# A change to a kernel

A Trainium2 kernel in raw Bass. Each change is traced through the code before it is run; then its result is given, and at the end why.

## The inputs

From the reference program:

~~~python
D_MODEL = 2048
BATCH = 1
SEQ = 256
DEPTH = 1
EPS = 1e-6
CHUNK = 128
A_GROUPS = 8
A_WIDTH = 1024
A_GROUP_DIM = A_WIDTH // A_GROUPS
B_WIDTH = 1024
SHORT_CONV = 3
ATTN_HEADS = 8
ATTN_HEAD_DIM = 128
C_WIDTH = ATTN_HEADS * ATTN_HEAD_DIM
IDX_HEADS = 16
IDX_HEAD_DIM = 64
TOPK_MAX = 256
Q_BLOCK = 128
NUM_BUCKETS = 32
MAX_DISTANCE = 128
NEG_INF = -1e30
SECTION_SIZES = (
    A_WIDTH, A_WIDTH, A_WIDTH,
    B_WIDTH, B_WIDTH, B_WIDTH, B_WIDTH,
    C_WIDTH, C_WIDTH, C_WIDTH, C_WIDTH,
    IDX_HEADS * IDX_HEAD_DIM, IDX_HEAD_DIM, IDX_HEADS,
    D_MODEL, D_MODEL, D_MODEL,
)
IN_COLS = 18512
kernel_name = "hybrid_gated_sgu_shortconv_dsa"
_drawn_inputs = setup_inputs
def setup_inputs(seed: int = 0) -> dict:
    key = jax.random.key(seed)
    ks = jax.random.split(key, 14)
    f32 = jnp.float32
    nrm = lambda k, shape, s: jax.random.normal(k, shape, f32) * s
    return {
        "x": nrm(ks[0], (BATCH, SEQ, D_MODEL), 1.0),
        "norm_g": 1.0 + nrm(ks[1], (DEPTH, D_MODEL), 0.02),
        "w_in": nrm(ks[2], (DEPTH, D_MODEL, IN_COLS), D_MODEL ** -0.5),
        "a_ws": nrm(ks[3], (DEPTH, A_GROUPS, CHUNK, CHUNK), CHUNK ** -0.5),
        "a_b": 1.0 + nrm(ks[4], (DEPTH, A_GROUPS, CHUNK), 0.1),
        "b_conv": nrm(ks[5], (DEPTH, SHORT_CONV, B_WIDTH), SHORT_CONV ** -0.5),
        "p_a": nrm(ks[6], (DEPTH, A_WIDTH, D_MODEL), A_WIDTH ** -0.5),
        "p_b": nrm(ks[7], (DEPTH, B_WIDTH, D_MODEL), B_WIDTH ** -0.5),
        "p_c": nrm(ks[8], (DEPTH, C_WIDTH, D_MODEL), C_WIDTH ** -0.5),
        "w_o": nrm(ks[9], (DEPTH, D_MODEL, D_MODEL), D_MODEL ** -0.5),
        "rel_bias": nrm(ks[10], (NUM_BUCKETS, ATTN_HEADS), 0.5),
        "final_g": 1.0 + nrm(ks[11], (D_MODEL,), 0.02),
    }
def setup_inputs(seed=0):
    import zlib
    import numpy as np
    out = dict(_drawn_inputs(seed))
    spreads = {}
    factors = {'norm_g': 3.01, 'final_g': 8.444, 'a_b': 5.079, 'rel_bias': 4.338}
    for name, (base, spread) in spreads.items():
        noise = np.random.default_rng([zlib.crc32(name.encode()), seed]).standard_normal(out[name].shape)
        drawn = base * np.exp(spread * noise) if base else spread * noise
        out[name] = __import__('jax').numpy.asarray(drawn.astype(out[name].dtype))
    for name, factor in factors.items():
        out[name] = (out[name] * factor).astype(out[name].dtype)
    return out
~~~

## The kernel

This version passes the check below. Parts that the changes do not touch are left out, as marked.

~~~python
from contextlib import ExitStack
import concourse.bass as bass
from concourse import mybir
F32 = mybir.dt.float32
F32R = mybir.dt.float32r
ACT = mybir.ActivationFunctionType
ALU = mybir.AluOpType
AX_X = mybir.AxisListType.X
P = 128
SEQ = 256
D = 2048
T = SEQ // P
KD = D // P
WIDTH = 1024
KW = WIDTH // P
HEADS = 8
IDX_HEADS = 16
IDX_DIM = 64
TOPK = 64
BUCKETS = 32
MAX_DISTANCE = 128
TAPS = 3
EPS = 1e-6
NEG = -1e30
TAKEN = -3e38
SCALE = float(P) ** -0.5
N = 512
RING = 4
KS = 2
SUB = KD // KS
SUBP = KW // KS
A_U, A_V, A_Z = 0, 1024, 2048
B_G, B_C, B_X, B_Z = 3072, 4096, 5120, 6144
C_Q, C_K, C_V, C_Z = 7168, 8192, 9216, 10240
I_Q, I_K = 11264, 12288
G_A, G_B, G_C = 12368, 14416, 16464
IKW = IDX_DIM + IDX_HEADS
# ... lines 38 to 52 left out
SUBO = SUBP0 + 4 * 3 * SUBP
SUBS = SUBO + 4 * SUB
CH1, CH2, CH3, CH4, CH5, CH6, CH7, CHP, CHO = 1, 5, 13, 15, 19, 27, 35, 37, 49
Q, K, V, BG, BX, BZ = 0, 2, 4, 6, 8, 10
EARLY = 12
CZ, IQ, BC, AZ, YB, AU, AV, GB, GC, GA = 0, 2, 2, 2, 2, 4, 6, 6, 10, 14
KEEP = 18
def trunk(nc, x, norm_g, w_in, a_ws, a_b, b_conv, p_a, p_b, p_c, w_o, rel_bias, final_g,
          identity, flip, buckets, out):
    table_dram = nc.dram_tensor("bias_table", (HEADS, N), F32).ap()
# ... lines 63 to 65 left out
    x_v = x[0].rearrange("(t p) d -> p t d", p=P)
    out_v = out[0].rearrange("(t p) d -> p t d", p=P)
    with ExitStack() as ctx:
        def sb(name, shape, dt=F32):
            return ctx.enter_context(nc.sbuf_tensor(name, shape, dt))
        def sem(name):
            return ctx.enter_context(nc.semaphore(name))
        raw = sb("raw", [P, RING, KS * N])
        wh = sb("wh", [P, RING, KS * N], F32R)
        wl = sb("wl", [P, RING, KS * N], F32R)
        hh = sb("hh", [P, KD, SEQ], F32R)
        hl = sb("hl", [P, KD, SEQ], F32R)
        guard = nc.sbuf_tensor("early", [P, T, EARLY * N], F32)
        early = guard.__enter__()
# ... lines 80 to 82 left out
        keep = sb("keep", [P, T, KEEP * N])
        ws_t = sb("ws_t", [P, KW, P])
        ident = sb("ident", [P, P])
        ik_t = sb("ik_t", [P, SEQ])
        iw = sb("iw", [P, T, IDX_HEADS])
        ab_t = sb("ab_t", [P, KW])
        conv_t = sb("conv_t", [P, TAPS, KW])
        stats = sb("stats", [P, 48])
        psum = ctx.enter_context(nc.psum_tensor("psum", [P, 8, N], F32))
        acc = [psum[:, t] for t in range(T)]
        bank = [psum[:, 2 + i] for i in range(6)]
        acc_p = [[psum[:, T * b + t] for t in range(T)] for b in range(3)]
        bank_m = [psum[:, 6 + i] for i in range(2)]
        def section(buf, slot, n=2):
            return buf[:, :, slot * N:(slot + n) * N]
        def chunk(buf, slot, t):
            return buf[:, t, bass.ds(slot * N, N)]
        def block(buf, slot, i):
            return buf[:, :, bass.ds(slot * N + i * P, P)]
        def blk(ap):
            return ap.rearrange("p (a c) -> p a c", c=P)
        x_s = section(keep, 4, 4)
        g_all = keep[:, 0, 8 * N:12 * N]
        xn = section(keep, 12, 4)
        ws_s = early[:, 0, 0:KW * P]
        small = early[:, 0, 2048:2048 + P]
        onehot = early[0:BUCKETS, 0, 2560:2560 + N]
        rel = early[0:BUCKETS, 0, 3072:3072 + HEADS]
        table = early[0:HEADS, 0, 3584:3584 + N]
        flip_s = early[:, 0, 4096:4096 + P]
        ik_s = early[:, 0, 4608:4608 + T * P]
        bias_rev = keep[:, 1, 8 * N:12 * N]
        bias = keep[:, 0, 8 * N:12 * N].rearrange("p (h s) -> p h s", h=HEADS)
        bias_m = keep[:, 0, 12 * N:18 * N].rearrange("p (h s) -> p h s", h=HEADS)
# ... lines 117 to 133 left out
        x_o = section(keep, 2, 4)
        fg_all = keep[:, 0, 10 * N:14 * N]
        y_out = section(keep, 14, 4)
        ssq = stats[:, 24:32].rearrange("p (t c) -> p t c", t=T)
        var, root, inv, tmp2 = stats[:, 32:34], stats[:, 34:36], stats[:, 36:38], stats[:, 38:40]
        x_loaded = [sem(f"x_loaded{t}") for t in range(T)]
        g_loaded = sem("g_loaded")
        small_loaded = sem("small_loaded")
        raw_loaded = [sem(f"raw_loaded{s}") for s in range(RING)]
        high_split = sem("high_split")
        low_split = sem("low_split")
        sub_used = sem("sub_used")
        tile0_done = sem("tile0_done")
        evac = [sem(f"evac{t}") for t in range(T)]
        sq_done, var_done, root_done = sem("sq_done"), sem("var_done"), sem("root_done")
        norm_step = sem("norm_step")
        xn_ready, xt_done, hh_ready, hl_ready = sem("xn_ready"), sem("xt_done"), sem("hh_ready"), sem("hl_ready")
        ikw_ready, ikt_done, ikt_ready = sem("ikw_ready"), sem("ikt_done"), sem("ikt_ready")
        small_done, small_ready, ws_masked = sem("small_done"), sem("small_ready"), sem("ws_masked")
        table_done, table_ready, table_stored = sem("table_done"), sem("table_ready"), sem("table_stored")
        bias_loaded, bias_done, bias_ready = sem("bias_loaded"), sem("bias_done"), sem("bias_ready")
# ... lines 155 to 165 left out
        mt_done, mh_ready, ml_ready = sem("mt_done"), sem("mh_ready"), sem("ml_ready")
        xo_loaded, fg_loaded, ssq_ready = sem("xo_loaded"), sem("fg_loaded"), sem("ssq_ready")
        xo_ready = [sem(f"xo_ready{t}") for t in range(T)]
        xg_ready, inv_ready, stored = sem("xg_ready"), sem("inv_ready"), sem("stored")
        y_ready = [sem(f"y_ready{t}") for t in range(T)]
        block_ = ctx.enter_context(nc.Block())
        @block_.sync
        def _(sp):
            for t in range(T):
                sp.dma_start(x_s[:, t], x_v[:, t]).then_inc(x_loaded[t], 16)
                if t == 0:
                    sp.dma_start(g_all, norm_g.to_broadcast([P, D])).then_inc(g_loaded, 16)
            for n in range(2):
                sp.dma_start(raw[:, n, 0:KW * IKW].rearrange("p (k c) -> p k c", k=KW),
                             w_in_v[:, n * KW:(n + 1) * KW, I_K:I_K + IKW]).then_inc(raw_loaded[n], 16)
            def load(n, slot, k0, weights, col):
                sp.wait_ge(low_split, n - RING + 1)
                sp.dma_start(raw[:, slot].rearrange("p (k c) -> p k c", k=KS),
                             weights[:, k0:k0 + KS, bass.ds(col, N)]).then_inc(raw_loaded[slot], 16)
            for g in range(2):
                sp.dma_start(raw[:, 2 + g].rearrange("p (k c) -> p k c", k=KS),
                             w_in_v[:, KS * g:KS * g + KS, C_Z:C_Z + N]).then_inc(raw_loaded[2 + g], 16)
            for g in range(2, SUB):
                load(SUB1 + g, (SUB1 + g) % RING, KS * g, w_in_v, C_Z)
            for g in range(SUB):
                load(SUB1 + SUB + g, (SUB1 + g) % RING, KS * g, w_in_v, C_Z + N)
            first = SUB1 + 2 * SUB
            for col, count in PHASE1[1:] + PHASE2 + PHASE3 + PHASE4 + PHASE5 + PHASE6 + PHASE7:
                with sp.Fori(0, count) as c:
                    for g in range(SUB):
                        load(first + SUB * c + g, (SUB1 + g) % RING, KS * g, w_in_v, col + N * c)
                first += SUB * count
            with sp.Fori(0, 4) as j:
                for b in range(3):
                    for g in range(SUBP):
                        n = SUBP * b + g
                        load(SUBP0 + 3 * SUBP * j + n, (SUB1 + n) % RING, KS * g, p_v[b], N * j)
            sp.wait_ge(yt_done, 8)
            sp.wait_ge(yl_ready, 12)
            sp.dma_start(x_o, x_v).then_inc(xo_loaded, 16)
            with sp.Fori(0, 4) as j:
                for g in range(SUB):
                    load(SUBO + SUB * j + g, (SUB1 + g) % RING, KS * g, w_o_v, N * j)
            sp.wait_ge(merge_ready, 4 * T)
            sp.dma_start(fg_all, final_g.unsqueeze(0).to_broadcast([P, D])).then_inc(fg_loaded, 16)
            for i in range(2 * T):
                t, half = i % T, slice((i // T) * WIDTH, (i // T + 1) * WIDTH)
                sp.wait_ge(y_ready[t], i // T + 1)
                sp.dma_start(out_v[:, t, half], y_out[:, t, half]).then_inc(stored, 16)
            sp.wait_ge(stored, 16 * 2 * T)
        @block_.gpsimd
        def _(pool):
            pool.dma_start(ident[:], identity).then_inc(small_loaded, 16)
            pool.dma_start(flip_s, flip).then_inc(small_loaded, 16)
            pool.dma_start(onehot, buckets).then_inc(small_loaded, 16)
            pool.dma_start(rel, rel_bias).then_inc(small_loaded, 16)
            pool.dma_start(small[0:KW], a_b[0]).then_inc(small_loaded, 16)
            pool.dma_start(small[KW:KW + TAPS * KW], b_conv[0].rearrange("r (k c) -> (r k) c", c=P)).then_inc(small_loaded, 16)
            pool.dma_start(ws_s.rearrange("p (g s) -> p g s", g=KW), a_ws[0].rearrange("g t s -> t g s")).then_inc(small_loaded, 16)
            pool.wait_ge(table_ready, 1)
            pool.dma_start(table_dram, table).then_inc(table_stored, 16)
            pool.wait_ge(table_stored, 16)
            pool.wait_ge(hl_ready, 2 * KD // 4)
            pool.dma_start(bias_rev.rearrange("p (h s) -> p h s", h=HEADS),
                           bass.AP(table_dram.tensor, 0, [[1, P], [N, HEADS], [1, SEQ]])).then_inc(bias_loaded, 16)
            pool.wait_ge(small_ready, 4)
            pool.affine_select(out=ws_t[:], in_=ws_t[:], compare_op=ALU.is_ge, fill=0.0, base=0,
                               pattern=[[0, KW], [1, P]], channel_multiplier=-1).then_inc(ws_masked, 1)
            pool.wait_ge(score_step, 1 + 4 * HEADS)
            for i, c in enumerate((0, SEQ)):
                pool.affine_select(out=score[:, c:c + P], in_=score[:, c:c + P], compare_op=ALU.is_ge, fill=NEG,
                                   base=0, pattern=[[-1, P]], channel_multiplier=1).then_inc(score_masked, 1)
            pool.wait_ge(mask_ready, 1)
            for c in (0, SEQ):
                pool.affine_select(out=mask[:, c:c + P], in_=mask[:, c:c + P], compare_op=ALU.is_ge, fill=NEG,
                                   base=0, pattern=[[-1, P]], channel_multiplier=1).then_inc(bias_masked, 1)
            pool.wait_ge(bias_masked, 2)
            pool.wait_ge(bias_ready, 4)
            for h in range(HEADS):
                pool.tensor_tensor(bias_m[:, h, 0:P], bias[:, h, P:SEQ], mask[:, 0:P], ALU.add).then_inc(bias_masked, 1)
                pool.tensor_tensor(bias_m[:, h, P:], bias[:, h], mask[:, P:], ALU.add).then_inc(bias_masked, 1)
            pool.wait_ge(fg_loaded, 16)
            for j in range(4):
                for t in range(T):
                    c = slice(j * N, (j + 1) * N)
                    pool.wait_ge(xo_ready[t], j + 1)
                    pool.tensor_tensor(y_out[:, t, c], x_o[:, t, c], fg_all[:, c], ALU.mult).then_inc(xg_ready, 1)
        @block_.scalar
        def _(act):
            def split(n, slot, turn, width=KS * N):
                act.wait_ge(raw_loaded[slot], 16 * (turn + 1))
                act.copy(wh[:, slot, 0:width], raw[:, slot, 0:width]).then_inc(high_split, 1)
            def split_ahead(base, it, per, g):
                act.wait_ge(sub_used, base + per * it + g + 1)
                split(0, (SUB1 + g) % RING, (base - SUB1) // RING + (per // RING) * it + (SUB1 + g) // RING + 1)
            def move(q, dst):
                act.wait_ge(tile0_done, q + 1)
                act.copy(dst, acc[0]).then_inc(evac[0], 1)
            for t in range(T):
                act.wait_ge(x_loaded[t], 16)
                act.activation(xn[:, t], x_s[:, t], ACT.Square, accum_out=ssq[:, t, 0:1]).then_inc(sq_done, 1)
                act.wait_ge(var_done, t + 1)
                act.activation(root[:, t:t + 1], var[:, t:t + 1], ACT.Sqrt).then_inc(root_done, 1)
            for n in range(2):
                split(n, n, 0, KW * IKW)
            for i in range(2 * KD // 4):
                t, k = i // 4, 4 * (i % 4)
                act.wait_ge(xt_done, i + 1)
                act.copy(hh[:, k:k + 4, t * P:(t + 1) * P], blk(bank[i % 6])).then_inc(hh_ready, 1)
            for n in range(2, 4):
                split(n, n, 0)
            act.wait_ge(sub_used, 1)
            split(4, 0, 1)
            act.wait_ge(sub_used, 2)
            act.wait_ge(tile0_done, 1)
            for i in range(2):
                act.copy(ik_s[:, i * IDX_DIM:(i + 1) * IDX_DIM], acc[0][:, 0:IDX_DIM]).then_inc(ikw_ready, 1)
            act.mul(iw[:, 0], acc[0][:, IDX_DIM:IKW], IDX_HEADS ** -0.5 * IDX_DIM ** -0.5).then_inc(evac[0], 1)
            split(5, 1, 1)
            act.wait_ge(small_done, 3)
            act.copy(ab_t[:], bank[2][:, 0:KW]).then_inc(small_ready, 1)
            act.copy(conv_t[:], bank[2][:, KW:KW + TAPS * KW].rearrange("p (r k) -> p r k", r=TAPS)).then_inc(small_ready, 1)
            for i in range(2):
                act.copy(ws_t[:, 4 * i:4 * i + 4], blk(bank[3 + i])).then_inc(small_ready, 1)
            act.wait_ge(table_done, 1)
            act.copy(table, bank[5][0:HEADS]).then_inc(table_ready, 1)
            act.wait_ge(ikt_done, 1)
            act.copy(ik_t[:], bank[0][:, 0:SEQ]).then_inc(ikt_ready, 1)
            with act.Fori(0, 4) as c:
                for g in range(SUB):
                    if g == SUB - 1:
# ... lines 297 to 299 left out
            for i in range(4):
                act.copy(keep[:, 0, (8 + i) * N:(9 + i) * N], bank[i]).then_inc(bias_ready, 1)
            with act.Fori(0, 8) as c:
                for g in range(SUB):
                    if g == 0:
                        act.copy(iq_s, block(keep, IQ, c)).then_inc(iq_ready, 1)
                    if g == 2:
                        act.wait_ge(iqt_done, c + 1)
                        act.copy(iq_t, bank[0][:, 0:SEQ]).then_inc(iqt_ready, 1)
                    if g == 4:
                        act.wait_ge(index_done, c + 1)
# ... lines 311 to 378 left out
            def high_merged(j, i):
                act.wait_ge(mt_done, 2 * j + i + 1)
                act.copy(hh[:, bass.ds(4 * j + 2 * i, 2)], bank_m[i].rearrange("p (k t) -> p k t", k=2)).then_inc(mh_ready, 1)
            def outputs(j, first):
                for n in range(3 * SUBP):
                    if n % SUBP == 0:
                        gate = (GC, GA, GB)[n // SUBP]
                        here = keep[:, :, bass.ds((gate + j) * N, N)]
                        act.activation(here, here, ACT.Sigmoid).then_inc(sig_ready, 1)
                    if n in (2, 3) and not first:
                        high_merged(j - 1, n - 2)
                    split_ahead(SUBP0, j, 3 * SUBP, n)
# ... lines 391 to 393 left out
            def squares(j):
                for t in range(T):
                    act.wait_ge(xo_ready[t], j + 1)
                    act.activation(part[:, t], x_o[:, t, bass.ds(j * N, N)], ACT.Square,
                                   accum_out=ssq[:, t, bass.ds(j, 1)]).then_inc(ssq_ready, 1)
            for g in range(SUB):
                if g in (2, 3):
# ... lines 401 to 409 left out
                    squares(2)
                split_ahead(SUBO, 3, SUB, g)
            squares(3)
            act.wait_ge(var_done, T + 1)
            act.activation(root, var, ACT.Sqrt).then_inc(root_done, 1)
            act.wait_ge(xg_ready, 4 * T)
            act.wait_ge(inv_ready, T + 1)
            for i in range(2):
                here = y_out[:, 0, i * WIDTH:(i + 1) * WIDTH]
                act.activation(here, here, ACT.Copy, scale=inv[:, 0:1]).then_inc(y_ready[0], 1)
        @block_.vector
        def _(dve):
            def split(n, slot, width=KS * N):
                dve.wait_ge(high_split, n + 1)
                dve.tensor_tensor(wl[:, slot, 0:width], raw[:, slot, 0:width], wh[:, slot, 0:width].bitcast(F32),
                                  ALU.subtract).then_inc(low_split, 1)
            def split_ahead(base, it, per, g):
                split(base + per * it + g + RING, (SUB1 + g) % RING)
            def move(q, last, dst):
                dve.wait_ge(sub_used, last + 1)
                dve.tensor_copy(dst, acc[1]).then_inc(evac[1], 1)
            steps, invs = [0], [0]
            def rsqrt(cols):
                v, r, i, s = (a[:, cols] for a in (var, root, inv, tmp2))
                for op in (lambda: dve.reciprocal(i, r),
                           lambda: dve.tensor_tensor(s, i, i, ALU.mult),
                           lambda: dve.tensor_tensor(s, s, v, ALU.mult),
                           lambda: dve.tensor_scalar(s, s, -0.5, 1.5, ALU.mult, ALU.add)):
                    op().then_inc(norm_step, 1)
                    steps[0] += 1
                    dve.wait_ge(norm_step, steps[0])
                invs[0] += 1
                dve.tensor_tensor(i, i, s, ALU.mult).then_inc(inv_ready, 1)
                dve.wait_ge(inv_ready, invs[0])
            for t in range(T):
                dve.wait_ge(sq_done, t + 1)
                dve.tensor_scalar(var[:, t:t + 1], ssq[:, t, 0:1], 1.0 / D, EPS, ALU.mult, ALU.add).then_inc(var_done, 1)
                dve.wait_ge(root_done, t + 1)
                dve.wait_ge(var_done, t + 1)
                rsqrt(slice(t, t + 1))
                if t == 0:
                    dve.wait_ge(g_loaded, 16)
                for i in range(4):
                    c = slice(i * N, (i + 1) * N)
                    dve.scalar_tensor_tensor(xn[:, t, c], x_s[:, t, c], inv[:, t:t + 1], g_all[:, c],
                                             ALU.mult, ALU.mult).then_inc(xn_ready, 1)
            for n in range(2):
                split(n, n, KW * IKW)
            for i in range(2 * KD // 4):
                t, k = i // 4, 4 * (i % 4)
                dve.wait_ge(hh_ready, i + 1)
                dve.tensor_tensor(hl[:, k:k + 4, t * P:(t + 1) * P], blk(bank[i % 6]),
                                  hh[:, k:k + 4, t * P:(t + 1) * P].bitcast(F32), ALU.subtract).then_inc(hl_ready, 1)
            for n in range(2, 4):
                split(n, n)
            split(4, 0)
            dve.wait_ge(sub_used, 2)
            for i in range(2):
                dve.tensor_copy(ik_s[:, P + i * IDX_DIM:P + (i + 1) * IDX_DIM], acc[1][:, 0:IDX_DIM]).then_inc(ikw_ready, 1)
            dve.tensor_scalar(iw[:, 1], acc[1][:, IDX_DIM:IKW], IDX_HEADS ** -0.5 * IDX_DIM ** -0.5, None,
                              ALU.mult).then_inc(evac[1], 1)
            split(5, 1)
            dve.memset(score, 0.0).then_inc(score_step, 1)
            with dve.Fori(0, 4) as c:
# ... lines 474 to 477 left out
            with dve.Fori(0, 8) as c:
                for g in range(SUB):
                    if g == 5:
                        for h in range(2):
                            dve.wait_ge(relu_ready, 2 * c + h + 1)
                            for t, s in enumerate((slice(0, P), slice(P, 384))):
                                if t == 0:
                                    dve.wait_ge(score_step, 4 * c + 2 * h + 1)
                                dve.scalar_tensor_tensor(score[:, s], relu[:, h, s], iw[:, t, bass.ds(2 * c + h, 1)],
                                                         score[:, s], ALU.mult, ALU.add).then_inc(score_step, 1)
                    if g == SUB - 1:
                        move(0, SUB2 + SUB * c + g, chunk(early, c, 1))
# ... lines 490 to 588 left out
            def low_merged(j, i):
                dve.wait_ge(mh_ready, 2 * j + i + 1)
                here = bass.ds(4 * j + 2 * i, 2)
                dve.tensor_tensor(hl[:, here], bank_m[i].rearrange("p (k t) -> p k t", k=2), hh[:, here].bitcast(F32),
                                  ALU.subtract).then_inc(ml_ready, 1)
            def outputs(j, first):
                for n in range(3 * SUBP):
                    if n in (2, 3) and not first:
                        low_merged(j - 1, n - 2)
                    if n % SUBP == SUBP - 1:
                        b = n // SUBP
                        gate = (GC, GA, GB)[b]
                        dst = merged if b == 0 else part
                        dve.wait_ge(sig_ready, 3 * j + b + 1)
                        dve.wait_ge(tile0_done, CHP + 3 * j + b + 1)
                        dve.tensor_tensor(dst[:, 0], acc_p[b][0], keep[:, 0, bass.ds((gate + j) * N, N)], ALU.mult).then_inc(evac[0], 1)
                        dve.wait_ge(sub_used, SUBP0 + 3 * SUBP * j + n + 1)
                        dve.tensor_tensor(dst[:, 1], acc_p[b][1], keep[:, 1, bass.ds((gate + j) * N, N)], ALU.mult).then_inc(evac[1], 1)
                        for t in range(T if b else 0):
                            dve.wait_ge(evac[t], CHP + 3 * j + b + 1)
                            if b == 2:
                                dve.wait_ge(merge_step, T * j + t + 1)
                            dve.tensor_tensor(merged[:, t], merged[:, t], part[:, t],
                                              ALU.add).then_inc(merge_step if b == 1 else merge_ready, 1)
                    split_ahead(SUBP0, j, 3 * SUBP, n)
            outputs(0, True)
            with dve.Fori(1, 4) as j:
                outputs(j, False)
            def residual(j, t):
                here = x_o[:, t, bass.ds(j * N, N)]
                dve.tensor_tensor(here, psum[:, bass.ds(T * j + t, 1)].rearrange("p a n -> p (a n)"), here,
                                  ALU.add).then_inc(xo_ready[t], 1)
            dve.wait_ge(xo_loaded, 16)
            for g in range(SUB):
# ... lines 623 to 625 left out
            with dve.Fori(1, 3) as j:
                for g in range(SUB):
                    if g == 0:
                        dve.wait_ge(sub_used, SUBO + SUB * j)
                        for t in range(T):
                            residual(j - 1, t)
                    split_ahead(SUBO, j, SUB, g)
            for g in range(SUB - RING):
                if g == 0:
                    dve.wait_ge(sub_used, SUBO + SUB * 3)
                    for t in range(T):
                        residual(2, t)
                split_ahead(SUBO, 3, SUB, g)
            dve.wait_ge(tile0_done, CHO + 4)
            residual(3, 0)
            dve.wait_ge(sub_used, SUBO + SUB * 4)
            residual(3, 1)
            dve.wait_ge(ssq_ready, T * 4)
            dve.reduce_sum(tmp2, ssq, AX_X).then_inc(norm_step, 1)
            steps[0] += 1
            dve.wait_ge(norm_step, steps[0])
            dve.tensor_scalar(var, tmp2, 1.0 / D, EPS, ALU.mult, ALU.add).then_inc(var_done, 1)
            dve.wait_ge(root_done, T + 1)
            dve.wait_ge(var_done, T + 1)
            rsqrt(slice(0, T))
            dve.wait_ge(xg_ready, 4 * T)
            for i in range(2):
                here = y_out[:, 1, i * WIDTH:(i + 1) * WIDTH]
                dve.tensor_scalar(here, here, inv[:, 1:2], None, ALU.mult).then_inc(y_ready[1], 1)
        @block_.tensor
        def _(pe):
            def product(n, slot, g, last, high, low, k0, q, width=N, ks=KS, free=None, dst=acc):
                pe.wait_ge(low_split, n + 1)
                w_h, w_l = (w[:, slot, 0:ks * width].rearrange("p (k c) -> p k c", k=ks) for w in (wh, wl))
                for t in range(T):
                    tok = slice(t * P, (t + 1) * P)
                    if g == 0 and free is not None:
                        pe.wait_ge(free[t], q)
                    for j in range(ks):
                        h, l = high[:, k0 + j, tok], low[:, k0 + j, tok]
                        start, stop = g == 0 and j == 0, last and j == ks - 1
                        to = dst[t][:, 0:width]
                        pe.matmul(to, h, w_h[:, j], start=start, stop=False)
                        pe.matmul(to, h, w_l[:, j], start=False, stop=False)
                        mm = pe.matmul(to, l, w_h[:, j], start=False, stop=stop)
                    if last and t == 0:
                        mm.then_inc(tile0_done, 1)
                mm.then_inc(sub_used, 1)
            def transpose(dst, src):
                return pe.transpose(dst, src, ident[:])
            pe.wait_ge(small_loaded, 16 * 7)
            for i in range(2 * KD // 4):
                t, k = i // 4, 4 * (i % 4)
                pe.wait_ge(xn_ready, i + 1)
                if i >= 6:
                    pe.wait_ge(hl_ready, i - 5)
                for j in range(4):
                    mm = transpose(bank[i % 6][:, j * P:(j + 1) * P], xn[:, t, (k + j) * P:(k + j + 1) * P])
                mm.then_inc(xt_done, 1)
            pe.wait_ge(hl_ready, 2 * KD // 4)
            for n in range(2):
                product(n, n, n, n == 1, hh, hl, n * KW, 0, width=IKW, ks=KW)
            some = KW + TAPS * KW
            pe.transpose(bank[2][:, 0:some], small[0:some], ident[0:some, 0:some]).then_inc(small_done, 1)
            for i in range(2):
                for j in range(4):
                    mm = transpose(bank[3 + i][:, j * P:(j + 1) * P], ws_s[:, (4 * i + j) * P:(4 * i + j + 1) * P])
                mm.then_inc(small_done, 1)
            pe.matmul(bank[5][0:HEADS], rel, onehot, start=True, stop=True).then_inc(table_done, 1)
            pe.wait_ge(ikw_ready, 4)
            for t in range(T):
                mm = transpose(bank[0][:, t * P:(t + 1) * P], ik_s[:, t * P:(t + 1) * P])
            mm.then_inc(ikt_done, 1)
            with pe.Fori(0, 4) as c:
                for g in range(SUB):
                    product(SUB1 + SUB * c + g, (SUB1 + g) % RING, g, g == SUB - 1, hh, hl, KS * g, CH1 + c, free=evac)
            pe.wait_ge(bias_loaded, 16)
            pe.wait_ge(ikt_ready, 1)
            for i in range(4):
                mm = pe.matmul(bank[i], flip_s, bias_rev[:, i * N:(i + 1) * N], start=True, stop=True)
            mm.then_inc(bias_done, 1)
            with pe.Fori(0, 8) as c:
                for g in range(SUB):
                    product(SUB2 + SUB * c + g, (SUB1 + g) % RING, g, g == SUB - 1, hh, hl, KS * g, CH2 + c, free=evac)
                    if g == 1:
                        pe.wait_ge(bias_ready, 4)
                        pe.wait_ge(iq_ready, c + 1)
                        for t in range(T):
                            mm = transpose(bank[0][:, t * P:(t + 1) * P], iq_s[:, t])
                        mm.then_inc(iqt_done, 1)
                    if g == 3:
                        pe.wait_ge(iqt_ready, c + 1)
                        for h in range(2):
                            half = slice(h * IDX_DIM, (h + 1) * IDX_DIM)
                            pe.matmul(bank[1 + h][:, 0:P], iq_t[half, 0:P], ik_t[half, 0:P], start=True, stop=True)
                            mm = pe.matmul(bank[1 + h][:, P:384], iq_t[half, P:SEQ], ik_t[half], start=True, stop=True)
                        mm.then_inc(index_done, 1)
            for c in range(2):
                for g in range(SUB):
# ... lines 725 to 781 left out
            def transpose_merged(j):
                pe.wait_ge(merge_ready, T * j + T)
                for i in range(2):
                    for k in range(2):
                        for t in range(T):
                            mm = transpose(bank_m[i][:, (2 * k + t) * P:(2 * k + t + 1) * P],
                                           merged[:, t, (2 * i + k) * P:(2 * i + k + 1) * P])
                    mm.then_inc(mt_done, 1)
            def outputs(j, first):
                for n in range(3 * SUBP):
                    b, g = n // SUBP, n % SUBP
                    free = evac if b == 0 or not first else None
                    product(SUBP0 + 3 * SUBP * j + n, (SUB1 + n) % RING, g, g == SUBP - 1, yh, yl,
                            b * KW + KS * g, CHP + 3 * j + b - (0 if first else 2), free=free, dst=acc_p[b])
                    if n == 1 and not first:
                        transpose_merged(j - 1)
# ... lines 798 to 801 left out
            def acc_o(j):
                return [psum[:, bass.ds(T * j + t, 1)].rearrange("p a n -> p (a n)") for t in range(T)]
# ... lines 804 to 813 left out
def yl_after(i):
    n = 2 * i + 1
    return (n + 1) // 2 + (n + 2) // 4
_INS = ['x', 'norm_g', 'w_in', 'a_ws', 'a_b', 'b_conv', 'p_a', 'p_b', 'p_c', 'w_o', 'rel_bias', 'final_g']
def _constants():
    import numpy as np
    eye = np.eye(P, dtype=np.float32)
    dist = np.maximum(SEQ - 1 - np.arange(N), 0)
    exact = BUCKETS // 2
    large = exact + (np.log(np.maximum(dist, 1) / exact) / np.log(MAX_DISTANCE / exact) * (BUCKETS - exact)).astype(np.int64)
    bucket = np.where(dist < exact, dist, np.minimum(large, BUCKETS - 1))
    onehot = (np.arange(BUCKETS)[:, None] == bucket[None]).astype(np.float32)
    return {"identity": eye, "flip": np.ascontiguousarray(eye[::-1]), "buckets": onehot}
def kernel(**inputs):
    import numpy as np
    import concourse.bacc as bacc
    from concourse.bass_utils import run_bass_kernel_spmd
    nc = bacc.Bacc("TRN2", target_bir_lowering=False, num_devices=1)
    arrays = {name: np.ascontiguousarray(inputs[name]) for name in _INS}
    arrays.update(_constants())
    args = [nc.dram_tensor(name, a.shape, F32, kind="ExternalInput").ap() for name, a in arrays.items()]
    out = nc.dram_tensor("out", (1, SEQ, D), F32, kind="ExternalOutput").ap()
    trunk(nc, *args, out)
    r = run_bass_kernel_spmd(nc, [arrays], core_ids=[0])
    return r.results[0]["out"]
~~~

## The check

Each version is built for the chip and then run in the instruction-level simulator with its race detector on. The run must end, and the outputs must be finite and agree with the reference within bounds. A version can fail by a data race, a semaphore race, a deadlock, NaN or inf, wrong values, a read of memory that it has not written, or a refusal by the build. The simulator fills memory that was never written with NaN and refuses most reads of bytes that still belong to an earlier tile.

## Change 1, to the kernel above

~~~diff
--- before.py
+++ after.py
@@ -102,15 +102,21 @@
         def blk(ap):
             return ap.rearrange("p (a c) -> p a c", c=P)
         x_s = section(keep, 4, 4)
-        g_all = keep[:, 0, 8 * N:12 * N]
-        xn = section(keep, 12, 4)
+        squared = section(keep, 0, 4)
+        xg = section(keep, 12, 4)
+        g_row = early[0:1, 1, 0:D]
+        ones = early[0:1, 1, 2048:2048 + P]
+        g_all = [psum[:, i] for i in (7, 6, 1, 0)]
+        g_s = keep[:, 0, 8 * N:12 * N]
+        diag = early[:, 1, 2560:2560 + T * P].rearrange("p (t c) -> p t c", t=T)
+        ikw_acc = psum[0:IKW, 7, 0:SEQ]
         ws_s = early[:, 0, 0:KW * P]
         small = early[:, 0, 2048:2048 + P]
         onehot = early[0:BUCKETS, 0, 2560:2560 + N]
         rel = early[0:BUCKETS, 0, 3072:3072 + HEADS]
         table = early[0:HEADS, 0, 3584:3584 + N]
         flip_s = early[:, 0, 4096:4096 + P]
-        ik_s = early[:, 0, 4608:4608 + T * P]
+        iw_s = early[IDX_DIM:IKW, 0, 4608:4608 + SEQ]
         bias_rev = keep[:, 1, 8 * N:12 * N]
         bias = keep[:, 0, 8 * N:12 * N].rearrange("p (h s) -> p h s", h=HEADS)
         bias_m = keep[:, 0, 12 * N:18 * N].rearrange("p (h s) -> p h s", h=HEADS)
@@ -136,9 +142,10 @@
         y_out = section(keep, 14, 4)
         ssq = stats[:, 24:32].rearrange("p (t c) -> p t c", t=T)
         var, root, inv, tmp2 = stats[:, 32:34], stats[:, 34:36], stats[:, 36:38], stats[:, 38:40]
-        x_loaded = [sem(f"x_loaded{t}") for t in range(T)]
+        scratch = stats[:, 40:41]
+        x_loaded = [sem(f"x_loaded{i}") for i in range(2 * T)]
         g_loaded = sem("g_loaded")
-        small_loaded = sem("small_loaded")
+        ident_loaded, small_loaded = sem("ident_loaded"), sem("small_loaded")
         raw_loaded = [sem(f"raw_loaded{s}") for s in range(RING)]
         high_split = sem("high_split")
         low_split = sem("low_split")
@@ -147,8 +154,10 @@
         evac = [sem(f"evac{t}") for t in range(T)]
         sq_done, var_done, root_done = sem("sq_done"), sem("var_done"), sem("root_done")
         norm_step = sem("norm_step")
-        xn_ready, xt_done, hh_ready, hl_ready = sem("xn_ready"), sem("xt_done"), sem("hh_ready"), sem("hl_ready")
-        ikw_ready, ikt_done, ikt_ready = sem("ikw_ready"), sem("ikt_done"), sem("ikt_ready")
+        const_ready, g_ready, g_copied, diag_ready = sem("const_ready"), sem("g_ready"), sem("g_copied"), sem("diag_ready")
+        xt_done, hh_ready, hl_ready = sem("xt_done"), sem("hh_ready"), sem("hl_ready")
+        xg_ready = [sem(f"xg_ready{t}") for t in range(T)]
+        iws_ready, iwt_done, iw_ready = sem("iws_ready"), sem("iwt_done"), sem("iw_ready")
         small_done, small_ready, ws_masked = sem("small_done"), sem("small_ready"), sem("ws_masked")
         table_done, table_ready, table_stored = sem("table_done"), sem("table_ready"), sem("table_stored")
         bias_loaded, bias_done, bias_ready = sem("bias_loaded"), sem("bias_done"), sem("bias_ready")
@@ -166,15 +175,14 @@
         mt_done, mh_ready, ml_ready = sem("mt_done"), sem("mh_ready"), sem("ml_ready")
         xo_loaded, fg_loaded, ssq_ready = sem("xo_loaded"), sem("fg_loaded"), sem("ssq_ready")
         xo_ready = [sem(f"xo_ready{t}") for t in range(T)]
-        xg_ready, inv_ready, stored = sem("xg_ready"), sem("inv_ready"), sem("stored")
+        xf_ready, inv_ready, stored = sem("xf_ready"), sem("inv_ready"), sem("stored")
         y_ready = [sem(f"y_ready{t}") for t in range(T)]
         block_ = ctx.enter_context(nc.Block())
         @block_.sync
         def _(sp):
-            for t in range(T):
-                sp.dma_start(x_s[:, t], x_v[:, t]).then_inc(x_loaded[t], 16)
-                if t == 0:
-                    sp.dma_start(g_all, norm_g.to_broadcast([P, D])).then_inc(g_loaded, 16)
+            for i in range(2 * T):
+                t, half = i // 2, slice((i % 2) * WIDTH, (i % 2 + 1) * WIDTH)
+                sp.dma_start(x_s[:, t, half], x_v[:, t, half]).then_inc(x_loaded[i], 16)
             for n in range(2):
                 sp.dma_start(raw[:, n, 0:KW * IKW].rearrange("p (k c) -> p k c", k=KW),
                              w_in_v[:, n * KW:(n + 1) * KW, I_K:I_K + IKW]).then_inc(raw_loaded[n], 16)
@@ -215,17 +223,21 @@
             sp.wait_ge(stored, 16 * 2 * T)
         @block_.gpsimd
         def _(pool):
-            pool.dma_start(ident[:], identity).then_inc(small_loaded, 16)
-            pool.dma_start(flip_s, flip).then_inc(small_loaded, 16)
-            pool.dma_start(onehot, buckets).then_inc(small_loaded, 16)
             pool.dma_start(rel, rel_bias).then_inc(small_loaded, 16)
             pool.dma_start(small[0:KW], a_b[0]).then_inc(small_loaded, 16)
             pool.dma_start(small[KW:KW + TAPS * KW], b_conv[0].rearrange("r (k c) -> (r k) c", c=P)).then_inc(small_loaded, 16)
+            pool.dma_start(onehot, buckets).then_inc(small_loaded, 16)
+            pool.dma_start(flip_s, flip).then_inc(small_loaded, 16)
             pool.dma_start(ws_s.rearrange("p (g s) -> p g s", g=KW), a_ws[0].rearrange("g t s -> t g s")).then_inc(small_loaded, 16)
+            for i in range(4):
+                c = slice(i * N, (i + 1) * N)
+                if i % 2 == 0:
+                    pool.wait_ge(x_loaded[2 + i // 2], 16)
+                pool.wait_ge(g_copied, i + 1)
+                pool.tensor_tensor(xg[:, 1, c], x_s[:, 1, c], g_s[:, c], ALU.mult).then_inc(xg_ready[1], 1)
             pool.wait_ge(table_ready, 1)
             pool.dma_start(table_dram, table).then_inc(table_stored, 16)
             pool.wait_ge(table_stored, 16)
-            pool.wait_ge(hl_ready, 2 * KD // 4)
             pool.dma_start(bias_rev.rearrange("p (h s) -> p h s", h=HEADS),
                            bass.AP(table_dram.tensor, 0, [[1, P], [N, HEADS], [1, SEQ]])).then_inc(bias_loaded, 16)
             pool.wait_ge(small_ready, 4)
@@ -249,7 +261,7 @@
                 for t in range(T):
                     c = slice(j * N, (j + 1) * N)
                     pool.wait_ge(xo_ready[t], j + 1)
-                    pool.tensor_tensor(y_out[:, t, c], x_o[:, t, c], fg_all[:, c], ALU.mult).then_inc(xg_ready, 1)
+                    pool.tensor_tensor(y_out[:, t, c], x_o[:, t, c], fg_all[:, c], ALU.mult).then_inc(xf_ready, 1)
         @block_.scalar
         def _(act):
             def split(n, slot, turn, width=KS * N):
@@ -259,38 +271,48 @@
                 act.wait_ge(sub_used, base + per * it + g + 1)
                 split(0, (SUB1 + g) % RING, (base - SUB1) // RING + (per // RING) * it + (SUB1 + g) // RING + 1)
             def move(q, dst):
-                act.wait_ge(tile0_done, q + 1)
+                act.wait_ge(tile0_done, q)
                 act.copy(dst, acc[0]).then_inc(evac[0], 1)
+            act.dma_start(g_row, norm_g).then_inc(g_loaded, 16)
+            act.dma_start(ident[:], identity).then_inc(ident_loaded, 16)
+            act.wait_ge(const_ready, 2)
+            act.activation(scratch, tmp2[:, 0:1], ACT.Sqrt)
             for t in range(T):
-                act.wait_ge(x_loaded[t], 16)
-                act.activation(xn[:, t], x_s[:, t], ACT.Square, accum_out=ssq[:, t, 0:1]).then_inc(sq_done, 1)
-                act.wait_ge(var_done, t + 1)
+                for i in range(2):
+                    if t == 0:
+                        for c in range(2 * i, 2 * i + 2):
+                            act.wait_ge(g_ready, c + 1)
+                            act.copy(g_s[:, c * N:(c + 1) * N], g_all[c]).then_inc(g_copied, 1)
+                    act.wait_ge(x_loaded[2 * t + i], 16)
+                    half = slice(i * WIDTH, (i + 1) * WIDTH)
+                    act.activation(squared[:, t, half], x_s[:, t, half], ACT.Square,
+                                   accum_out=ssq[:, t, i:i + 1]).then_inc(sq_done, 1)
+                act.wait_ge(var_done, 2 * t + 2)
                 act.activation(root[:, t:t + 1], var[:, t:t + 1], ACT.Sqrt).then_inc(root_done, 1)
-            for n in range(2):
-                split(n, n, 0, KW * IKW)
             for i in range(2 * KD // 4):
                 t, k = i // 4, 4 * (i % 4)
+                if i == 4:
+                    for n in range(2):
+                        split(n, n, 0, KW * IKW)
                 act.wait_ge(xt_done, i + 1)
-                act.copy(hh[:, k:k + 4, t * P:(t + 1) * P], blk(bank[i % 6])).then_inc(hh_ready, 1)
+                act.copy(hh[:, k:k + 4, t * P:(t + 1) * P], blk(bank[i % 4])).then_inc(hh_ready, 1)
             for n in range(2, 4):
                 split(n, n, 0)
             act.wait_ge(sub_used, 1)
             split(4, 0, 1)
             act.wait_ge(sub_used, 2)
-            act.wait_ge(tile0_done, 1)
-            for i in range(2):
-                act.copy(ik_s[:, i * IDX_DIM:(i + 1) * IDX_DIM], acc[0][:, 0:IDX_DIM]).then_inc(ikw_ready, 1)
-            act.mul(iw[:, 0], acc[0][:, IDX_DIM:IKW], IDX_HEADS ** -0.5 * IDX_DIM ** -0.5).then_inc(evac[0], 1)
+            act.mul(iw_s, ikw_acc[IDX_DIM:IKW], IDX_HEADS ** -0.5 * IDX_DIM ** -0.5).then_inc(iws_ready, 1)
+            act.copy(ik_t[0:IDX_DIM], ikw_acc[0:IDX_DIM]).then_inc(evac[0], 1)
             split(5, 1, 1)
             act.wait_ge(small_done, 3)
-            act.copy(ab_t[:], bank[2][:, 0:KW]).then_inc(small_ready, 1)
-            act.copy(conv_t[:], bank[2][:, KW:KW + TAPS * KW].rearrange("p (r k) -> p r k", r=TAPS)).then_inc(small_ready, 1)
+            act.copy(ab_t[:], bank[1][:, 0:KW]).then_inc(small_ready, 1)
+            act.copy(conv_t[:], bank[1][:, KW:KW + TAPS * KW].rearrange("p (r k) -> p r k", r=TAPS)).then_inc(small_ready, 1)
             for i in range(2):
-                act.copy(ws_t[:, 4 * i:4 * i + 4], blk(bank[3 + i])).then_inc(small_ready, 1)
+                act.copy(ws_t[:, 4 * i:4 * i + 4], blk(bank[2 + i])).then_inc(small_ready, 1)
             act.wait_ge(table_done, 1)
-            act.copy(table, bank[5][0:HEADS]).then_inc(table_ready, 1)
-            act.wait_ge(ikt_done, 1)
-            act.copy(ik_t[:], bank[0][:, 0:SEQ]).then_inc(ikt_ready, 1)
+            act.copy(table, bank[4][0:HEADS]).then_inc(table_ready, 1)
+            act.wait_ge(iwt_done, 1)
+            act.copy(iw[:], bank[0][:, 0:T * IDX_HEADS].rearrange("p (t h) -> p t h", t=T)).then_inc(iw_ready, 1)
             with act.Fori(0, 4) as c:
                 for g in range(SUB):
                     if g == SUB - 1:
@@ -410,9 +432,9 @@
                     squares(2)
                 split_ahead(SUBO, 3, SUB, g)
             squares(3)
-            act.wait_ge(var_done, T + 1)
+            act.wait_ge(var_done, 2 * T + 1)
             act.activation(root, var, ACT.Sqrt).then_inc(root_done, 1)
-            act.wait_ge(xg_ready, 4 * T)
+            act.wait_ge(xf_ready, 4 * T)
             act.wait_ge(inv_ready, T + 1)
             for i in range(2):
                 here = y_out[:, 0, i * WIDTH:(i + 1) * WIDTH]
@@ -441,33 +463,48 @@
                 invs[0] += 1
                 dve.tensor_tensor(i, i, s, ALU.mult).then_inc(inv_ready, 1)
                 dve.wait_ge(inv_ready, invs[0])
-            for t in range(T):
-                dve.wait_ge(sq_done, t + 1)
-                dve.tensor_scalar(var[:, t:t + 1], ssq[:, t, 0:1], 1.0 / D, EPS, ALU.mult, ALU.add).then_inc(var_done, 1)
+            dve.memset(tmp2, 1.0).then_inc(const_ready, 1)
+            dve.memset(ones, 1.0).then_inc(const_ready, 1)
+            def variance(t):
+                dve.wait_ge(sq_done, 2 * t + 1)
+                dve.tensor_scalar(tmp2[:, t:t + 1], ssq[:, t, 0:1], 1.0 / D, EPS, ALU.mult, ALU.add).then_inc(var_done, 1)
+                dve.wait_ge(sq_done, 2 * t + 2)
+                dve.wait_ge(var_done, 2 * t + 1)
+                dve.scalar_tensor_tensor(var[:, t:t + 1], ssq[:, t, 1:2], 1.0 / D, tmp2[:, t:t + 1],
+                                         ALU.mult, ALU.add).then_inc(var_done, 1)
+            def diagonal(t):
                 dve.wait_ge(root_done, t + 1)
-                dve.wait_ge(var_done, t + 1)
+                dve.wait_ge(var_done, 2 * t + 2)
                 rsqrt(slice(t, t + 1))
                 if t == 0:
-                    dve.wait_ge(g_loaded, 16)
-                for i in range(4):
-                    c = slice(i * N, (i + 1) * N)
-                    dve.scalar_tensor_tensor(xn[:, t, c], x_s[:, t, c], inv[:, t:t + 1], g_all[:, c],
-                                             ALU.mult, ALU.mult).then_inc(xn_ready, 1)
-            for n in range(2):
-                split(n, n, KW * IKW)
+                    dve.wait_ge(ident_loaded, 16)
+                dve.tensor_scalar(diag[:, t], ident[:], inv[:, t:t + 1], None, ALU.mult).then_inc(diag_ready, 1)
+            dve.wait_ge(const_ready, 2)
+            for i in range(4):
+                c = slice(i * N, (i + 1) * N)
+                if i % 2 == 0:
+                    dve.wait_ge(x_loaded[i // 2], 16)
+                dve.wait_ge(g_copied, i + 1)
+                dve.tensor_tensor(xg[:, 0, c], x_s[:, 0, c], g_s[:, c], ALU.mult).then_inc(xg_ready[0], 1)
+                if i == 1:
+                    variance(0)
+                if i == 2:
+                    diagonal(0)
+            variance(1)
+            diagonal(1)
             for i in range(2 * KD // 4):
                 t, k = i // 4, 4 * (i % 4)
+                if i == 4:
+                    for n in range(2):
+                        split(n, n, KW * IKW)
                 dve.wait_ge(hh_ready, i + 1)
-                dve.tensor_tensor(hl[:, k:k + 4, t * P:(t + 1) * P], blk(bank[i % 6]),
+                dve.tensor_tensor(hl[:, k:k + 4, t * P:(t + 1) * P], blk(bank[i % 4]),
                                   hh[:, k:k + 4, t * P:(t + 1) * P].bitcast(F32), ALU.subtract).then_inc(hl_ready, 1)
             for n in range(2, 4):
                 split(n, n)
             split(4, 0)
-            dve.wait_ge(sub_used, 2)
-            for i in range(2):
-                dve.tensor_copy(ik_s[:, P + i * IDX_DIM:P + (i + 1) * IDX_DIM], acc[1][:, 0:IDX_DIM]).then_inc(ikw_ready, 1)
-            dve.tensor_scalar(iw[:, 1], acc[1][:, IDX_DIM:IKW], IDX_HEADS ** -0.5 * IDX_DIM ** -0.5, None,
-                              ALU.mult).then_inc(evac[1], 1)
+            dve.wait_ge(evac[0], 1)
+            dve.tensor_copy(ik_t[IDX_DIM:P], ik_t[0:IDX_DIM]).then_inc(evac[1], 1)
             split(5, 1)
             dve.memset(score, 0.0).then_inc(score_step, 1)
             with dve.Fori(0, 4) as c:
@@ -600,7 +637,7 @@
                         gate = (GC, GA, GB)[b]
                         dst = merged if b == 0 else part
                         dve.wait_ge(sig_ready, 3 * j + b + 1)
-                        dve.wait_ge(tile0_done, CHP + 3 * j + b + 1)
+                        dve.wait_ge(tile0_done, CHP + 3 * j + b)
                         dve.tensor_tensor(dst[:, 0], acc_p[b][0], keep[:, 0, bass.ds((gate + j) * N, N)], ALU.mult).then_inc(evac[0], 1)
                         dve.wait_ge(sub_used, SUBP0 + 3 * SUBP * j + n + 1)
                         dve.tensor_tensor(dst[:, 1], acc_p[b][1], keep[:, 1, bass.ds((gate + j) * N, N)], ALU.mult).then_inc(evac[1], 1)
@@ -636,7 +673,7 @@
                     for t in range(T):
                         residual(2, t)
                 split_ahead(SUBO, 3, SUB, g)
-            dve.wait_ge(tile0_done, CHO + 4)
+            dve.wait_ge(tile0_done, CHO + 3)
             residual(3, 0)
             dve.wait_ge(sub_used, SUBO + SUB * 4)
             residual(3, 1)
@@ -646,9 +683,9 @@
             dve.wait_ge(norm_step, steps[0])
             dve.tensor_scalar(var, tmp2, 1.0 / D, EPS, ALU.mult, ALU.add).then_inc(var_done, 1)
             dve.wait_ge(root_done, T + 1)
-            dve.wait_ge(var_done, T + 1)
+            dve.wait_ge(var_done, 2 * T + 1)
             rsqrt(slice(0, T))
-            dve.wait_ge(xg_ready, 4 * T)
+            dve.wait_ge(xf_ready, 4 * T)
             for i in range(2):
                 here = y_out[:, 1, i * WIDTH:(i + 1) * WIDTH]
                 dve.tensor_scalar(here, here, inv[:, 1:2], None, ALU.mult).then_inc(y_ready[1], 1)
@@ -673,34 +710,52 @@
                 mm.then_inc(sub_used, 1)
             def transpose(dst, src):
                 return pe.transpose(dst, src, ident[:])
-            pe.wait_ge(small_loaded, 16 * 7)
+            pe.wait_ge(const_ready, 2)
+            pe.wait_ge(g_loaded, 16)
+            for i in range(4):
+                pe.matmul(g_all[i], ones, g_row[:, i * N:(i + 1) * N], start=True, stop=True).then_inc(g_ready, 1)
             for i in range(2 * KD // 4):
                 t, k = i // 4, 4 * (i % 4)
-                pe.wait_ge(xn_ready, i + 1)
-                if i >= 6:
-                    pe.wait_ge(hl_ready, i - 5)
+                if k == 0:
+                    pe.wait_ge(diag_ready, t + 1)
+                pe.wait_ge(xg_ready[t], i % 4 + 1)
+                if t == 1:
+                    pe.wait_ge(hl_ready, i - 3)
                 for j in range(4):
-                    mm = transpose(bank[i % 6][:, j * P:(j + 1) * P], xn[:, t, (k + j) * P:(k + j + 1) * P])
+                    mm = pe.matmul(bank[i % 4][:, j * P:(j + 1) * P], xg[:, t, (k + j) * P:(k + j + 1) * P], diag[:, t],
+                                   start=True, stop=True)
                 mm.then_inc(xt_done, 1)
-            pe.wait_ge(hl_ready, 2 * KD // 4)
-            for n in range(2):
-                product(n, n, n, n == 1, hh, hl, n * KW, 0, width=IKW, ks=KW)
+            for k in range(KD):
+                n, i = k // KW, k % KW
+                if i == 0:
+                    pe.wait_ge(low_split, n + 1)
+                if k % 4 == 0:
+                    pe.wait_ge(hl_ready, KD // 4 + k // 4 + 1)
+                w_h, w_l = (w[:, n, i * IKW:(i + 1) * IKW] for w in (wh, wl))
+                pe.matmul(ikw_acc, w_h, hh[:, k], start=k == 0, stop=False)
+                pe.matmul(ikw_acc, w_l, hh[:, k], start=False, stop=False)
+                mm = pe.matmul(ikw_acc, w_h, hl[:, k], start=False, stop=k == KD - 1)
+                if k == KW - 1:
+                    mm.then_inc(sub_used, 1)
+            mm.then_inc(sub_used, 1)
             some = KW + TAPS * KW
-            pe.transpose(bank[2][:, 0:some], small[0:some], ident[0:some, 0:some]).then_inc(small_done, 1)
+            pe.wait_ge(small_loaded, 16 * 6)
+            pe.transpose(bank[1][:, 0:some], small[0:some], ident[0:some, 0:some]).then_inc(small_done, 1)
             for i in range(2):
                 for j in range(4):
-                    mm = transpose(bank[3 + i][:, j * P:(j + 1) * P], ws_s[:, (4 * i + j) * P:(4 * i + j + 1) * P])
+                    mm = transpose(bank[2 + i][:, j * P:(j + 1) * P], ws_s[:, (4 * i + j) * P:(4 * i + j + 1) * P])
                 mm.then_inc(small_done, 1)
-            pe.matmul(bank[5][0:HEADS], rel, onehot, start=True, stop=True).then_inc(table_done, 1)
-            pe.wait_ge(ikw_ready, 4)
+            pe.matmul(bank[4][0:HEADS], rel, onehot, start=True, stop=True).then_inc(table_done, 1)
+            pe.wait_ge(iws_ready, 1)
             for t in range(T):
-                mm = transpose(bank[0][:, t * P:(t + 1) * P], ik_s[:, t * P:(t + 1) * P])
-            mm.then_inc(ikt_done, 1)
+                mm = pe.transpose(bank[0][:, t * IDX_HEADS:(t + 1) * IDX_HEADS], iw_s[:, t * P:(t + 1) * P],
+                                  ident[IDX_DIM:IKW, IDX_DIM:IKW])
+            mm.then_inc(iwt_done, 1)
             with pe.Fori(0, 4) as c:
                 for g in range(SUB):
                     product(SUB1 + SUB * c + g, (SUB1 + g) % RING, g, g == SUB - 1, hh, hl, KS * g, CH1 + c, free=evac)
             pe.wait_ge(bias_loaded, 16)
-            pe.wait_ge(ikt_ready, 1)
+            pe.wait_ge(iw_ready, 1)
             for i in range(4):
                 mm = pe.matmul(bank[i], flip_s, bias_rev[:, i * N:(i + 1) * N], start=True, stop=True)
             mm.then_inc(bias_done, 1)
~~~

### Trace

1. The hunks in order, with what each touches.
 - Views: `squared` (keep slots 0-3), `xg` (12-15), `g_row`/`ones`/`diag` in `early[:,1]`, `g_all` now PSUM banks 7, 6, 1, 0, `g_s` in keep row 0 slots 8-11, `ikw_acc` bank 7, `iw_s` on early partitions 64-79.
 - Semaphores: `scratch`, four `x_loaded`, `ident_loaded`, `const_ready`, `g_ready`, `g_copied`, `diag_ready`, `xg_ready[t]`, `iws_ready`, `iwt_done`, `iw_ready`, `xf_ready`.
 - Sync: x arrives in four half loads.
 - Pool: six small loads, token tile 1 of `xg`, and a removed `hl_ready` wait.
 - Scalar: `g_row` and `ident` DMAs, a dummy Sqrt, g copies, half squares, `bank[i % 4]`, index key moves.
 - Vector: two memsets, `variance`, `diagonal`, token tile 0 of `xg`, moved splits, a copy into `ik_t[IDX_DIM:P]`.
 - `tile0_done` thresholds drop by one; `var_done` ends at 2T+1.
 - Tensor: g broadcast, diagonal matmuls, transposed index product, small and iw transposes.

2. g broadcast. `pe.matmul(g_all[i], ones, g_row[...])` has K=1 and M=128 on partition 0, N=512, so it fills one bank with g on every row. `const_ready` 2 covers `ones`; `g_loaded` 16 covers `g_row`, whose [1, 2048] shape equals `norm_g`. ScalarE waits `g_ready, c + 1` before reading each bank. The four matmuls use four different banks, so ScalarE copying bank 7 while PE writes 6 does not collide.

3. Does the start-up chain close into a cycle? ScalarE: g copies 0 and 1, square half 0, g copies 2 and 3, square half 1 (`sq_done` 2), then wait `var_done` 2. VectorE: `xg` pieces 0 and 1 (`g_copied` 2), then `variance(0)` waits `sq_done` 1 and 2, which need only g copies and loads, giving `var_done` 1 and 2. Piece 2 follows, then `diagonal(0)` waits `root_done` 1, available after `var_done` 2. Piece 3 follows. For t=1, the squares need nothing further of VectorE once `var_done` 2 is met; `variance(1)` reaches 4 and ScalarE waits 2·1+2=4. No cycle.

4. Is `tmp2` safe? The memset ends in `const_ready`; ScalarE and VectorE both wait 2. The dummy Sqrt reads `tmp2[:, 0:1]` and carries no increment, while `variance(0)` overwrites that column. VectorE waits `sq_done` 1, attached to a later ScalarE instruction; the Trainium skill's PSUM page states ScalarE's queue is strict FIFO, so the read precedes that increment. `scratch` has no printed reader. `rsqrt` reuses `tmp2` as `s` only after `var_done, 2 * t + 2`. The total is 1/D·(ssq0+ssq1)+EPS, with EPS entering once.

5. Is the normalised value the same? `pe.matmul(bank[i % 4][...], xg[:, t, ...], diag[:, t])` gives xg.T @ diag(inv): element (d, tok) is x·g·inv. That equals the former transpose of xn. Operands are F32, `start=True, stop=True`; a later `start` in the bank clears bits, not data, and nothing accumulates across the slices.

6. Bank reuse. i=0..3 use psum 2-5. At i=4, `pe.wait_ge(hl_ready, i - 3)` is 1: VectorE has finished bank[0], itself after `hh_ready` 1, so both readers are done. At i=7 the wait is 4, for bank[3]. `ident` needs its own arrival: `diagonal(0)` waits `ident_loaded` 16, and PE gets `diag_ready`, which therefore covers PE's later reads of `ident`.

7. Pool's share. `xg[:, 1, c]` waits `x_loaded[2 + i // 2]` (2, 2, 3, 3) and `g_copied` 1..4. PE waits `xg_ready[1]` 1..4. Does the removed `hl_ready` wait expose `bias_rev`? It is keep row 1, slots 8-11. Live neighbours are `squared` 0-3, `x_s` 4-7, `xg` 12-15 and `g_s` in row 0 only, so no byte is shared. `bias` later overwrites `g_s`, after `bias_done`, which follows PE's waits on both `xg_ready`.

8. Splits moved to i==4. ScalarE does i=0..3, then splits 0 and 1 (`high_split` 2); VectorE does hl 0..3, then its two. PE's i=4 needs only `diag_ready` 2 and `hl_ready` 1, both earlier. The split order 0, 1, 2, 3, 4 is kept, so `low_split, n + 1` still means split n.

9. Index product. k=0 waits `low_split` 1 and `hl_ready` 4+0+1=5: tile i=4 supplies hh/hl k 0-3 of token tile 1, and token tile 0 came with 1..4. k=4 waits 6; k=8 waits `low_split` 2 and 7; k=12 waits 8. Weights [128, 80] against [128, 256], both F32R, give out [80, 256] in bank 7, with one `start` at k=0 and the same three split products. Bank 7 last held `g_all[0]`, copied before `xg_ready`. `sub_used` rises at k=7 and at k=15, two in all as before; ScalarE's `split(4, 0, 1)` after `sub_used` 1 overwrites slot 0 when it is free, and slot 1 after 2.

10. Moves of the result. After `sub_used` 2, ScalarE writes `iw_s` from PSUM partitions 64-79 to the same SBUF partitions, and `ik_t[0:64]` with `evac[0]` 1. VectorE waits `evac[0]` 1 and copies `ik_t[0:64]` to partitions 64-127, raising `evac[1]` to 1. One SBUF input, starts at 0 and 64: the two-input quadrant hazard does not arise. PE's first product waits `evac[t]` ≥ CH1 = 1, which both meet; PE's later reads of both halves of `ik_t` follow that wait.

11. iw. The transpose takes [16, 128] on partitions 64-79 with `ident[64:80, 64:80]`, a unit block on the same partitions, and writes [128, 16] per t into bank[0]. Start 64 is a legal row tile. The `iw` copy views 32 columns as (t h), matching. VectorE reads `iw` after `relu_ready`; PE's `iw_ready` wait precedes its index matmuls, so the chain reaches the ScalarE copy.

12. Small tensors. Six increments exist and PE waits 96. Outputs go to bank 1, 2, 3, 4 (psum 3-6), free after `hl_ready` 8; psum 6's g copy is long past. ScalarE reads banks 1, 2, 3, 4 accordingly, while PE's next writes to bank[0] are elsewhere. The flip matmuls wait `iw_ready`, issued after those copies in the FIFO.

13. Counts. The old index product raised `tile0_done` once; the new one does not. `move` waits q: for CH1=1, c=0 that is 1, the first phase-1 chunk. `CHP + 3 * j + b` and `CHO + 3` shift alike: CHO=49 gives 52, the 52nd and last. `var_done` ends at 5, matching `2 * T + 1`; `xf_ready` reaches 8. Lines left out that might wait on `tile0_done` cannot be judged.

14. Later reuse. `squared` bytes (slots 0-3) are rewritten by the CZ moves, which follow PE's first product and thus `evac`. `score`'s place is in lines left out; its memset follows `evac[0]` 1, which lies behind `sub_used` 2, so the new early users have finished except `iw_s`, which lies in the columns of the old `ik_s`.

15. Weighing: no printed line yields a fault. The riskiest new access is the cross-partition `ik_t` copy read by PE at partition 64, closed by `dve.wait_ge(evac[0], 1)` and PE's `evac` wait. The remaining doubt is a hidden `tile0_done` wait or the detector's view of the unsignalled Sqrt. The forecast is a pass.

Verdict before the run: it passes the check (chance of passing: 86 in 100).

### Result

The version passed the check.

## Why change 1 passed

A near version failed with a data race:

~~~text
PsumBankConflict: PSUM bank conflict (core 0): Activation READ(psum) and the earlier DVE READ(psum) both use PSUM bank 7, partitions 0-31, and nothing orders them: the earlier instruction is DVE instruction #36 and engine Activation is only synchronized with DVE instructions through #32.
Prior Instruction I-2192 : DVE TensorCopy wait:S[sub_used]>=2 out=[dt.float32@ik_t_set+16384:[[256, 64], [1, 256]]] in=[dt.float32@psum_set+3584:[[4096, 64], [1, 256]]]  update:S[evac1]++1
Current Instruction I-1199 : ACT TensorCopy out=[dt.float32@ik_t_set:[[256, 64], [1, 256]]] in=[dt.float32@psum_set+3584:[[4096, 64], [1, 256]]]  update:S[evac0]++1
~~~

From that version to this one:

~~~diff
--- before.py
+++ after.py
@@ -504,6 +504,6 @@
                 split(n, n)
             split(4, 0)
-            dve.wait_ge(sub_used, 2)
-            dve.tensor_copy(ik_t[IDX_DIM:P], ikw_acc[0:IDX_DIM]).then_inc(evac[1], 1)
+            dve.wait_ge(evac[0], 1)
+            dve.tensor_copy(ik_t[IDX_DIM:P], ik_t[0:IDX_DIM]).then_inc(evac[1], 1)
             split(5, 1)
             dve.memset(score, 0.0).then_inc(score_step, 1)
~~~

The place where the near version broke was the second copy of the index keys. `ikw_acc` is `psum[0:IKW, 7, 0:SEQ]`, and ScalarE reads it twice after `sub_used` 2: `act.mul(iw_s, ikw_acc[IDX_DIM:IKW], ...)` and `act.copy(ik_t[0:IDX_DIM], ikw_acc[0:IDX_DIM])`. Both halves of `ik_t` need the same 64 rows.

In the near version VectorE took its half from `ikw_acc[0:IDX_DIM]` after `dve.wait_ge(sub_used, 2)`. That wait orders it behind PE only. The message names the pair: the DVE TensorCopy into the upper half of `ik_t` and the ACT TensorCopy into the lower half, both reading bank 7, partitions 0-31, unordered.

The passing version has `dve.wait_ge(evac[0], 1)` and reads `ik_t[0:IDX_DIM]`. VectorE now starts after ScalarE's copy has completed and touches SBUF instead of bank 7.

The rule comes from the message and from the Trainium skill's PSUM page: two engines in one bank and 32-partition quadrant collide, reads against reads included. The old kernel was protected by separate banks: ScalarE read `acc[0]`, VectorE `acc[1]`.

PE sees both halves, since its first phase-1 product waits `evac` at `CH1`, 1, for both tiles. A run of the near version on a chip: not run.

The trace in hindsight. The forecast was right. Step 10 decided it: it closed the `ik_t` copy with `evac[0]` 1, though as a read after write and a quadrant question, without naming the bank 7 read-read conflict that the line also prevents. Step 2 raised bank collisions only for PE against ScalarE. Step 1 lists `scratch`, which is a view of `stats`, among the semaphores, and the "needs only" of step 8 leaves out Pool's `xg_ready[1]` 1, for which PE also waits at i=4; neither slip touches the verdict. Steps 13 and 14 left hidden `tile0_done` waits and the place of `score` open; the pass settles both for the simulator, along with the unsignalled Sqrt that step 15 doubted.

To carry over. When a change merges two accumulators in separate PSUM banks into one that ScalarE and VectorE both evacuate, check that a semaphore orders their reads wherever both touch the same 32-partition quadrant of that bank, or that only one of them reads it there, since a shared wait on the producer does not order them.
